# A change to a kernel

A Trainium2 kernel in Tile. Each change is traced through the code before it is run; then its result is given, and at the end why.

## The inputs

From the reference program:

~~~python
D_MODEL = 1024
BATCH = 1
SEQ = 2048
DEPTH = 1
DEC_BATCH = 8
DEC_SEQ = 4
PAST_LEN = 16384
PAGE_SIZE = 128
CHUNK = 128
A_WIDTH = D_MODEL // 2
A_GROUPS = 4
A_GDIM = A_WIDTH // A_GROUPS
POOL_WINDOWS = (2, 4, 8, 16)
B_GROUPS = len(POOL_WINDOWS)
B_WIDTH = D_MODEL // 4
B_GDIM = B_WIDTH // B_GROUPS
POOL_STATE = max(POOL_WINDOWS) - 1
MEM_LEN = 256
C_HEADS = 4
C_WIDTH = D_MODEL // 4
C_HEAD_DIM = C_WIDTH // C_HEADS
N_BRANCH = 3
D_IN = 2 * A_WIDTH + B_WIDTH + C_WIDTH + N_BRANCH * D_MODEL
D_FF = ((8 * D_MODEL // 3) + 127) // 128 * 128
CONV_W = 3
EPS = 1e-6
kernel_name = "hybrid_gmlp_pool_memxattn_decoder_step"
_drawn_inputs = setup_inputs
def setup_inputs(seed: int = 0) -> dict:
    key = jax.random.key(seed)
    ks = jax.random.split(key, 29)
    f32 = jnp.float32
    def nrm(k, shape, scale=1.0):
        return jax.random.normal(k, shape, f32) * scale
    def gain(k, shape):
        return 1.0 + 0.05 * jax.random.normal(k, shape, f32)
    L = DEPTH
    return {
        'x_prompt': nrm(ks[0], (BATCH, SEQ, D_MODEL)),
        'x_sample': nrm(ks[1], (DEC_BATCH, DEC_SEQ, D_MODEL)),
        'mem_prompt': nrm(ks[2], (BATCH, MEM_LEN, D_MODEL)),
        'cache_mem_k': nrm(ks[3], (L, DEC_BATCH, MEM_LEN, C_HEADS, C_HEAD_DIM)),
        'cache_mem_v': nrm(ks[4], (L, DEC_BATCH, MEM_LEN, C_HEADS, C_HEAD_DIM)),
        'state_pool': nrm(ks[5], (L, DEC_BATCH, POOL_STATE, B_WIDTH)),
        'state_conv': nrm(ks[6], (L, DEC_BATCH, CONV_W - 1, D_FF)),
        'norm_mix_pre': gain(ks[7], (L, D_MODEL)),
        'norm_mix_post': gain(ks[8], (L, D_MODEL)),
        'norm_ffn_pre': gain(ks[9], (L, D_MODEL)),
        'norm_ffn_post': gain(ks[10], (L, D_MODEL)),
        'w_in': nrm(ks[11], (L, D_MODEL, D_IN), D_MODEL ** -0.5),
        'b_gate': nrm(ks[12], (L, N_BRANCH * D_MODEL), 0.01),
        'gmlp_ln_g': gain(ks[13], (L, A_WIDTH)),
        'gmlp_ln_b': nrm(ks[14], (L, A_WIDTH), 0.01),
        'w_spatial': nrm(ks[15], (L, A_GROUPS, CHUNK, CHUNK), CHUNK ** -0.5),
        'b_spatial': gain(ks[16], (L, A_GROUPS, CHUNK)),
        'w_pool': nrm(ks[17], (L, B_GROUPS, B_GDIM, B_GDIM), B_GDIM ** -0.5),
        'pool_scale': gain(ks[18], (L, B_WIDTH)),
        'mem_norm': gain(ks[19], (L, D_MODEL)),
        'w_mem_kv': nrm(ks[20], (L, D_MODEL, 2 * C_WIDTH), D_MODEL ** -0.5),
        'w_branch_a': nrm(ks[21], (L, A_WIDTH, D_MODEL), A_WIDTH ** -0.5),
        'w_branch_b': nrm(ks[22], (L, B_WIDTH, D_MODEL), B_WIDTH ** -0.5),
        'w_branch_c': nrm(ks[23], (L, C_WIDTH, D_MODEL), C_WIDTH ** -0.5),
        'w_out': nrm(ks[24], (L, D_MODEL, D_MODEL), D_MODEL ** -0.5),
        'w_up': nrm(ks[25], (L, D_MODEL, 2 * D_FF), D_MODEL ** -0.5),
        'conv_w': nrm(ks[26], (L, CONV_W, D_FF), CONV_W ** -0.5),
        'conv_b': nrm(ks[27], (L, D_FF), 0.01),
        'w_down': nrm(ks[28], (L, D_FF, D_MODEL), D_FF ** -0.5),
    }
def setup_inputs(seed=0):
    import zlib
    import numpy as np
    out = dict(_drawn_inputs(seed))
    spreads = {}
    factors = {'b_gate': 8.0, 'gmlp_ln_b': 6.026, 'conv_b': 8.0}
    for name, (base, spread) in spreads.items():
        noise = np.random.default_rng([zlib.crc32(name.encode()), seed]).standard_normal(out[name].shape)
        drawn = base * np.exp(spread * noise) if base else spread * noise
        out[name] = __import__('jax').numpy.asarray(drawn.astype(out[name].dtype))
    for name, factor in factors.items():
        out[name] = (out[name] * factor).astype(out[name].dtype)
    return out
~~~

## The kernel

This version passes the check below. Parts that the changes do not touch are left out, as marked.

~~~python
from contextlib import ExitStack
from functools import partial
import concourse.bass as bass
import concourse.tile as tile
from concourse import mybir
from concourse.masks import make_identity
from concourse._compat import with_exitstack
F32 = mybir.dt.float32
F32R = mybir.dt.float32r
AF = mybir.ActivationFunctionType
ALU = mybir.AluOpType
AX = mybir.AxisListType
P = 128
D = 1024
SEQ = 2048
NB = 4
TB = 512
NTT = 4
NS = 32
SB = 1
AW = 512
BW = 256
M = 256
DFF = 2816
NF = DFF // P
EPS = 1e-6
PSTATE = 15
NTB = TB + NS
NFM = 2 * P + NS
FSB = 1024
GRP = 2
def subs_of(n):
    k = -(-n // 512)
    step = n // k
    return [(i * step, step) for i in range(k)]
@with_exitstack
def decoder_step(ctx: ExitStack, tc: tile.TileContext, A: dict, O: dict):
    nc = tc.nc
    V, S, G, T, DMA = nc.vector, nc.scalar, nc.gpsimd, nc.tensor, nc.sync
    PS = bass.MemoryType.PSUM
    ctx.enter_context(nc.allow_non_contiguous_dma(reason="weight column blocks"))
    perm = ctx.enter_context(tc.tile_pool(name="perm", bufs=1))
    big = ctx.enter_context(tc.tile_pool(name="big", bufs=6))
    rawp = ctx.enter_context(tc.tile_pool(name="rawp", bufs=2))
    ring = ctx.enter_context(tc.tile_pool(name="ring", bufs=3))
    stat = ctx.enter_context(tc.tile_pool(name="stat", bufs=4))
    w4 = ctx.enter_context(tc.tile_pool(name="w4", bufs=4))
    psm = ctx.enter_context(tc.tile_pool(name="psm", bufs=5, space=PS))
    pst = ctx.enter_context(tc.tile_pool(name="pst", bufs=3, space=PS))
    hdp = ctx.enter_context(tc.tile_pool(name="hdp", bufs=1, space=bass.MemoryType.DRAM))
    def mm():
        return psm.tile([P, 512], F32, name="mm", tag="mm")
    def tp():
        return pst.tile([P, 512], F32, name="tp", tag="tp")
    hd = [hdp.tile([P, D], F32, name=f"hd{i}") for i in range(SEQ // P)]
    hds = hdp.tile([NS, D], F32, name="hds")
    x2 = A["x_prompt"].rearrange("b t d -> (b t) d")
    xs2 = A["x_sample"].rearrange("b t d -> (b t) d")
    w_in = A["w_in"][0].rearrange("(k p) c -> p k c", p=P)
# ... lines 60 to 65 left out
    ident = perm.tile([P, P], F32, name="ident")
    make_identity(nc, ident)
    mhalf = perm.tile([P, 1], F32, name="mhalf")
    G.memset(mhalf, -0.5)
    def load_raw(*parts):
        r = rawp.tile([P, 2048], F32, name="raw", tag="raw")
        o = 0
        views = []
        for ap in parts:
            n = ap.shape[1] * ap.shape[2]
            v = r[:, o:o + n].rearrange("p (a b) -> p a b", a=ap.shape[1])
            DMA.dma_start(v, ap)
            views.append(v)
            o += n
        return r, views
    def split_unit(src):
        a, b = src.shape[1], src.shape[2]
        u = ring.tile([P, 2, 1024], F32R, name="u", tag="u")
        uv = u.rearrange("p s (a b) -> p s a b", a=a)
        S.copy(uv[:, 0], src)
        V.tensor_tensor(uv[:, 1], src, uv[:, 0].bitcast(F32), ALU.subtract)
        return uv
    def pair_units(ap):
        _, (v,) = load_raw(ap)
        return lambda i: split_unit(v[:, :, i * P:(i + 1) * P])
    def xk(halves, k, hl, c0, n):
        per = halves[0].shape[2]
        return halves[k // per][:, hl, k % per, c0:c0 + n]
    def mtile(ps, u, xT, c0, n, ks=range(8)):
        ks = list(ks)
        for i, k in enumerate(ks):
            T.matmul(ps, lhsT=u[:, 0, k], rhs=xk(xT, k, 0, c0, n), start=i == 0, stop=False)
            T.matmul(ps, lhsT=u[:, 0, k], rhs=xk(xT, k, 1, c0, n), start=False, stop=False)
            T.matmul(ps, lhsT=u[:, 1, k], rhs=xk(xT, k, 0, c0, n), start=False, stop=i == len(ks) - 1)
    def tok_mm(ps, lh, ll, wh, wl, first, last):
        T.matmul(ps, lhsT=lh, rhs=wh, start=first, stop=False)
        T.matmul(ps, lhsT=lh, rhs=wl, start=False, stop=False)
        T.matmul(ps, lhsT=ll, rhs=wh, start=False, stop=last)
    def rstd_of(ss, n, scale):
        r = stat.tile([P, 1], F32, name="rs", tag="rs")
        G.tensor_scalar(r[:n], ss, scale, EPS, ALU.mult, ALU.add)
        r2 = stat.tile([P, 1], F32, name="rs2", tag="rs2")
        G.tensor_tensor(r2[:n], r[:n], mhalf[:n], ALU.pow)
        return r2[:n]
    def row_bcast(pool, src, name, tag=None):
        t = pool.tile([P, src.shape[-1]], F32, name=name, tag=tag or name)
        DMA.dma_start(t, src.partition_broadcast(P) if len(src.shape) == 1 else src.broadcast_to([P, src.shape[-1]]))
        return t
    def row_rstd(y, n):
        ss2 = stat.tile([P, 2], F32, name="ss2", tag="ss2")
        for ch in range(2):
            jk = tp()
            S.activation(jk[:n], y[:, ch * 512:(ch + 1) * 512], AF.Square, accum_out=ss2[:n, ch:ch + 1])
        return rstd2(ss2, n)
    def rstd2(ss2, n):
        ss = stat.tile([P, 1], F32, name="ss", tag="ss")
        G.tensor_tensor(ss[:n], ss2[:n, 0:1], ss2[:n, 1:2], ALU.add)
        return rstd_of(ss[:n], n, 1.0 / D)
    def norm_transpose(src, n, grow, dst, c0, loaded=False):
        if loaded:
            xt = src
        else:
            xt = w4.tile([P, D], F32, name="xt", tag="w4")
            DMA.dma_start(xt[:n], src)
        r = row_rstd(xt[:n], n)
        V.scalar_tensor_tensor(xt[:n], xt[:n], r, grow[:n], ALU.mult, ALU.mult)
        per = dst[0].shape[2]
        for q in range(2):
            t = tp()
            for i in range(4):
                k = 4 * q + i
                T.transpose(t[:, i * n:(i + 1) * n], xt[:n, k * P:(k + 1) * P], ident[:n, :n])
            for h in range(4 // per):
                d = dst[(4 * q) // per + h]
                tv = t[:, h * per * n:(h + 1) * per * n].rearrange("p (k c) -> p k c", c=n)
                S.copy(d[:, 0, :, c0:c0 + n], tv)
                V.tensor_tensor(d[:, 1, :, c0:c0 + n], tv, d[:, 0, :, c0:c0 + n].bitcast(F32), ALU.subtract)
    def w3(ps, wh, wl, xh, xl, first, last):
        T.matmul(ps, lhsT=wh, rhs=xh, start=first, stop=False)
        T.matmul(ps, lhsT=wh, rhs=xl, start=False, stop=False)
        T.matmul(ps, lhsT=wl, rhs=xh, start=False, stop=last)
    def back_rows(fm, c0, n):
        rows = w4.tile([P, D], F32, name="rows", tag="w4")
        for q in range(2):
            t = tp()
            for i in range(4):
                T.transpose(t[:n, i * P:(i + 1) * P], fm[:, 4 * q + i, c0:c0 + n], ident)
            S.copy(rows[:n, q * 512:(q + 1) * 512], t[:n])
        return rows
    def finish(y, n, grow, rsrc, dst, eng, rr=None):
        if rr is None:
            rr = w4.tile([P, D], F32, name="rr", tag="w4")
        DMA.dma_start(rr[:n], rsrc)
        r = row_rstd(y, n)
        V.scalar_tensor_tensor(y, y, r, grow[:n], ALU.mult, ALU.mult)
        eng.tensor_tensor(y, y, rr[:n], ALU.add)
        DMA.dma_start(dst, y)
    vecs = perm.tile([P, 114], F32, name="vecs")
    vb = perm.tile([P, 24], F32, name="vb")
    carry = perm.tile([P, 2, NF], F32, name="carry")
    G.memset(carry, 0.0)
    scT = perm.tile([P, 16, NF], F32, name="scT")
    def stage_h(s):
        fpre = row_bcast(w4, A["norm_ffn_pre"], "fpre", tag="w4")
        hT = [big.tile([P, 2, 2, FSB + NS], F32R, name="hT", tag="half") for _ in range(4)]
        for ti in range(FSB // P):
            norm_transpose(hd[s * (FSB // P) + ti], P, fpre, hT, ti * P)
        if s == 1:
            norm_transpose(hds, NS, fpre, hT, FSB)
        return hT
    with ExitStack() as mctx:
        mc = mctx.enter_context(tc.tile_pool(name="mc", bufs=1, reuse_waits="tile"))
        w2 = mctx.enter_context(tc.tile_pool(name="w2", bufs=10, reuse_waits="tile"))
        ep = mctx.enter_context(tc.tile_pool(name="ep", bufs=1, reuse_waits="tile"))
        kT = mc.tile([P, 2, 2, M], F32R, name="kT")
        Vm = mc.tile([P, 2, M], F32, name="Vm")
        def new_half():
            return big.tile([P, 2, 4, NTB], F32R, name="half", tag="half")
        def stage_x(b):
            xT = [new_half(), new_half()]
            for tt in range(NTT):
                r0 = b * TB + tt * P
                norm_transpose(x_first if r0 == 0 else x2[r0:r0 + P], P, pre_row, xT, tt * P, r0 == 0)
            if b == SB:
                norm_transpose(xs2, NS, pre_row, xT, TB)
            return xT
        C = {}
        def stage_consts():
            vl = w4.tile([P, D], F32, name="vl", tag="w4")
            DMA.dma_start(vl[0:24, 0:P], A["b_gate"][0].rearrange("(r p) -> r p", p=P))
            DMA.dma_start(vl[24:90, 0:P], A["conv_w"][0].rearrange("k (f p) -> (k f) p", p=P))
            DMA.dma_start(vl[90:112, 0:P], A["conv_b"][0].rearrange("(r p) -> r p", p=P))
            DMA.dma_start(vl[112:114, 0:P], A["pool_scale"][0].rearrange("(r p) -> r p", p=P))
            t = tp()
            T.transpose(t[:, 0:114], vl[:114, 0:P], ident[:114, :114])
            V.tensor_copy(vecs, t[:, 0:114])
            V.tensor_scalar(vb, t[:, 0:24], 0.5, None, ALU.mult)
            st = A["state_conv"].rearrange("l b j (f p) -> (l b j f) p", p=P)
            sl_ = w4.tile([P, D], F32, name="stc", tag="w4")
            t = tp()
            for i, (r0, rn) in enumerate(((0, 128), (128, 128), (256, 96))):
                DMA.dma_start(sl_[:rn, i * P:(i + 1) * P], st[r0:r0 + rn])
                T.transpose(t[:, r0:r0 + rn], sl_[:rn, i * P:(i + 1) * P], ident[:rn, :rn])
            V.tensor_copy(scT.rearrange("p r f -> p (r f)"), t[:, 0:352])
            lng = row_bcast(mc, A["gmlp_ln_g"], "lng")
            lnb = row_bcast(mc, A["gmlp_ln_b"], "lnb")
            bsp = mc.tile([P, 4, P], F32, name="bsp")
            DMA.dma_start(bsp, A["b_spatial"].rearrange("o g t -> o (g t)").broadcast_to([P, 4 * P]).rearrange("p (g t) -> p g t", g=4))
            wsT = mc.tile([P, 4, P], F32, name="wsT")
            wsn = w4.tile([P, D], F32, name="wsn", tag="w4")
            wv = wsn[:, 0:512].rearrange("p (g s) -> p g s", g=4)
            DMA.dma_start(wv, A["w_spatial"][0].rearrange("g t s -> t g s"))
            G.affine_select(out=wv, in_=wv, compare_op=ALU.is_ge, fill=0.0, base=0,
                            pattern=[[0, 4], [-1, P]], channel_multiplier=1)
            t = tp()
            for g in range(4):
                T.transpose(t[:, g * P:(g + 1) * P], wv[:, g], ident)
            V.tensor_copy(wsT.rearrange("p g t -> p (g t)"), t)
            wbd = mc.tile([NS, 4, NS], F32, name="wbd")
            wbn = w4.tile([P, D], F32, name="wbn", tag="w4")
            wbv = wbn[:NS, 0:4 * NS].rearrange("p (g s) -> p g s", g=4)
            G.memset(wbv, 0.0)
            for b in range(8):
                DMA.dma_start(wbv[4 * b:4 * b + 4, :, 4 * b:4 * b + 4],
                              A["w_spatial"][0][:, 0:4, 0:4].rearrange("g t s -> t g s"))
            G.affine_select(out=wbv, in_=wbv, compare_op=ALU.is_ge, fill=0.0, base=0,
                            pattern=[[0, 4], [-1, NS]], channel_multiplier=1)
            t = tp()
            for g in range(4):
                T.transpose(t[:NS, g * NS:(g + 1) * NS], wbv[:, g], ident[:NS, :NS])
            V.tensor_copy(wbd.rearrange("p g t -> p (g t)"), t[:NS, 0:4 * NS])
            wpb = mc.tile([P, 2, P], F32, name="wpb")
            G.memset(wpb, 0.0)
            for g in range(4):
                r = (g % 2) * 64
                DMA.dma_start(wpb[r:r + 64, g // 2, r:r + 64], A["w_pool"][0, g])
            icnt = mc.tile([P, 2, PSTATE], F32, name="icnt")
            DMA.dma_start(icnt, A["icnt"])
            hal = mc.tile([P, 2, PSTATE], F32, name="hal")
            G.memset(hal, 0.0)
            post_row = row_bcast(mc, A["norm_mix_post"], "post_row")
            C.update(lng=lng, lnb=lnb, bsp=bsp, wsT=wsT, wbd=wbd, wpb=wpb, icnt=icnt, hal=hal, post_row=post_row)
        def stage_mem():
            mrow = row_bcast(w4, A["mem_norm"], "mrow", tag="w4")
            memT = big.tile([P, 8, M], F32, name="memT", tag="half")
            for mt in range(2):
                xn = w4.tile([P, D], F32, name="xt", tag="w4")
# ... lines 253 to 273 left out
            km = w4.tile([P, D], F32, name="km", tag="w4")
# ... lines 275 to 287 left out
        def win3(ap, nb):
            return ap.rearrange("p (b l) -> p b l", b=nb)
        def pool_mean(E, i, nb, L, out, first):
            def w2v():
                s = w2.tile([P, NTB], F32, name="s", tag="w2")
                return win3(s[:, 0:nb * L], nb)
            Tn = L - PSTATE
            s = w2v()
            if i == 0:
                V.tensor_tensor(s[:, :, 13:L], E[:, :, 13:L], E[:, :, 12:L - 1], ALU.add)
                s2 = w2v()
                V.tensor_tensor(s2[64:, :, 15:L], s[64:, :, 15:L], s[64:, :, 13:L - 2], ALU.add)
                lo, hi, wl, wh = s, s2, 2, 4
            else:
                V.tensor_tensor(s[:, :, 1:L], E[:, :, 1:L], E[:, :, 0:L - 1], ALU.add)
                s4 = w2v()
                V.tensor_tensor(s4[:, :, 3:L], s[:, :, 3:L], s[:, :, 1:L - 2], ALU.add)
                s8 = s
                V.tensor_tensor(s8[:, :, 7:L], s4[:, :, 7:L], s4[:, :, 3:L - 4], ALU.add)
                V.tensor_tensor(s4[64:, :, 15:L], s8[64:, :, 15:L], s8[64:, :, 7:L - 8], ALU.add)
                lo, hi, wl, wh = s8, s4, 8, 16
            for (a, z, sw, w) in ((0, 64, lo, wl), (64, P, hi, wh)):
                V.scalar_tensor_tensor(out[a:z], sw[a:z, :, 15:L], 1.0 / w, E[a:z, :, 15:L],
                                       ALU.mult, ALU.subtract)
                if first:
                    V.tensor_tensor(out[a:z, 0, 0:15], sw[a:z, 0, 15:30], C["icnt"][a:z, i], ALU.mult)
                    V.tensor_tensor(out[a:z, 0, 0:15], out[a:z, 0, 0:15], E[a:z, 0, 15:30], ALU.subtract)
        def mixer(b, xT):
            smp = b == SB
            n_all = NTB if smp else TB
            subs = subs_of(n_all)
            tts = [(tt * P, P) for tt in range(NTT)] + ([(TB, NS)] if smp else [])
            psv = [mm() for _ in tts]
            for kh in range(2):
                _, (wr,) = load_raw(w_in[:, 4 * kh:4 * kh + 4, AW:2 * AW])
                for kq in range(2):
                    u = split_unit(wr[:, 2 * kq:2 * kq + 2])
                    for ti, (c0, n) in enumerate(tts):
                        for k in range(2):
                            kk = 4 * kh + 2 * kq + k
                            tok_mm(psv[ti][:n], xk(xT, kk, 0, c0, n), xk(xT, kk, 1, c0, n),
                                   u[:, 0, k], u[:, 1, k], kk == 0, kk == 7)
            if b == 0:
                stage_consts()
            vns = []
            for ti, (c0, n) in enumerate(tts):
                vg = w2.tile([P, NTB], F32, name="vg", tag="w2")
                vv = vg[:n, 0:AW]
                S.activation(vv, psv[ti][:n], AF.Gelu_apprx_tanh)
                bs = stat.tile([P, 6], F32, name="bs", tag="bs")
                V.bn_stats(bs[:n], vv)
                ba = stat.tile([P, 2], F32, name="ba", tag="ba")
                V.bn_aggr(ba[:n], bs[:n])
                r = rstd_of(ba[:n, 1:2], n, 1.0)
                V.scalar_tensor_tensor(vv, vv, ba[:n, 0:1], C["lng"][:n], ALU.subtract, ALU.mult)
                V.scalar_tensor_tensor(vv, vv, r, C["lnb"][:n], ALU.mult, ALU.add)
                vns.append(vg)
                if c0 == TB:
                    DMA.dma_start(O["new_gmlp_v"].rearrange("l b t c -> (l b t) c"), vv)
            brA, brB = new_half(), new_half()
            pu = pair_units(w_in[:, :, 2 * AW:2 * AW + BW])
            pooled = []
            if smp:
                spn = w4.tile([P, D], F32, name="spn", tag="w4")
                DMA.dma_start(spn[:120, 0:BW], A["state_pool"].rearrange("l b s c -> (l b s) c"))
                DMA.dma_start(O["new_pool_sample"][0][:, 0:11], A["state_pool"][0][:, 4:15])
                nps = w4.tile([P, D], F32, name="nps", tag="w4")
            if b == NB - 1:
                npp = w4.tile([P, D], F32, name="npp", tag="w4")
            for i in range(2):
                u = pu(i)
                E = w2.tile([P, NTB], F32, name="E", tag="w2")[:, 0:PSTATE + TB]
                V.tensor_copy(E[:, 0:PSTATE], C["hal"][:, i])
                if smp:
                    Es = ep.tile([P, 8 * 19], F32, name="Es")
# ... lines 363 to 366 left out
                for (c0, n) in subs:
                    ps = mm()
                    mtile(ps[:, :n], u, xT, c0, n)
                    e = min(c0 + n, TB)
                    S.copy(E[:, PSTATE + c0:PSTATE + e], ps[:, 0:e - c0])
                    if smp and e < c0 + n:
                        V.tensor_copy(Es3[:, :, 15:19], win3(ps[:, e - c0:n], 8))
                V.tensor_copy(C["hal"][:, i], E[:, TB:TB + PSTATE])
                po = w2.tile([P, NTB], F32, name="po", tag="w2")
                pool_mean(win3(E, 1), i, 1, PSTATE + TB, win3(po[:, 0:TB], 1), b == 0)
                if smp:
                    pool_mean(Es3, i, 8, 19, win3(po[:, TB:NTB], 8), False)
                    t = tp()
                    sc = w2.tile([P, NTB], F32, name="sc", tag="w2")
# ... lines 381 to 400 left out
            qq = big.tile([P, 2, 2, NTB], F32R, name="qq", tag="half")
            qT = []
            if smp:
                sw = big.tile([P, 4352], F32, name="sw", tag="half")
# ... lines 405 to 424 left out
            for ti in range(NTT):
# ... lines 426 to 433 left out
                nm = stat.tile([P, 2, 2], F32, name="nm", tag="nm")
                sm = stat.tile([P, 4], F32, name="sm", tag="sm")
                pr = w4.tile([P, 4, M], F32, name="pr", tag="w4")
# ... lines 437 to 445 left out
                pT = w4.tile([P, 4, 2, P], F32, name="pT", tag="w4")
# ... lines 447 to 465 left out
            for gp in range(2):
                pu = pair_units(w_in[:, :, gp * 256:gp * 256 + 256])
                for gi in range(2):
                    g = 2 * gp + gi
                    u = pu(gi)
                    ug = w2.tile([P, NTB], F32, name="ug", tag="w2")
# ... lines 472 to 479 left out
                    av = w2.tile([P, NTB], F32, name="av", tag="w2")
# ... lines 481 to 496 left out
            for jp in range(4):
                c = slice(jp * 256, jp * 256 + 256)
                gates = {}
                for i in range(3):
                    pu = pair_units(w_in[:, :, 1536 + i * D + jp * 256:1536 + i * D + jp * 256 + 256])
                    for jj in range(2):
                        j = 2 * jp + jj
                        u = pu(jj)
                        gt = w2.tile([P, NTB], F32, name="gt", tag="w2")
                        for (c0, n) in subs:
                            ps = mm()
                            mtile(ps[:, :n], u, xT, c0, n)
                            S.activation(gt[:, c0:c0 + n], ps[:, :n], AF.Tanh,
                                         bias=vb[:, i * 8 + j:i * 8 + j + 1], scale=0.5)
                        gates[i, jj] = gt
                r, _ = load_raw(w_a[:, :, c], w_b[:, :, c], w_c[:, :, c])
                rv = r.rearrange("p (k c) -> p k c", k=8)
                for jj in range(2):
# ... lines 515 to 517 left out
                    for (c0, n) in subs:
                        for gt, ks in ((g0, range(4)), (g1, range(4, 6)), (g2, range(6, 8))):
                            ps = mm()
                            mtile(ps[:, :n], u, [brA, brB], c0, n, ks)
                            V.scalar_tensor_tensor(gt[:, c0:c0 + n], gt[:, c0:c0 + n], 1.0, ps[:, :n],
                                                   ALU.add, ALU.mult)
                    V.tensor_tensor(g0[:, 0:n_all], g0[:, 0:n_all], g1[:, 0:n_all], ALU.add)
                    V.tensor_tensor(g0[:, 0:n_all], g0[:, 0:n_all], g2[:, 0:n_all], ALU.add)
                    hi = mg[j // 4][:, 0, j % 4, 0:n_all]
                    S.activation(hi, g0[:, 0:n_all], AF.Copy, scale=0.5)
                    V.scalar_tensor_tensor(mg[j // 4][:, 1, j % 4, 0:n_all], g0[:, 0:n_all], 0.5,
                                           hi.bitcast(F32), ALU.mult, ALU.subtract)
            return mg
        def outproj(b, mg):
            smp = b == SB
            nt = NTT - 2 if smp else NTT
            if b < NB - 1:
                mix = big.tile([P, 4352], F32, name="mix", tag="half")
                mixv = [[mix[:, ti * D + ch * 512:ti * D + (ch + 1) * 512] for ti in range(nt)] for ch in range(2)]
            else:
                mixv = [[w2.tile([P, NTB], F32, name="mixh", tag="w2")[:, 0:512] for _ in range(nt)] for _ in range(2)]
            if smp:
                mixF = mix[:, 2 * D:2 * D + 8 * NFM].rearrange("p (m c) -> p m c", m=8)
            ss2 = [stat.tile([P, 2], F32, name="ss2", tag="ss2") for _ in range(nt)]
            for ch in range(2):
                pso = [mm() for _ in range(nt)]
                if smp:
                    psf = [mm(), mm(), mm(), tp()]
                for kh in range(2):
                    _, (wr,) = load_raw(w_out[:, 4 * kh:4 * kh + 4, ch * 512:(ch + 1) * 512])
                    for kq in range(2):
                        u = split_unit(wr[:, 2 * kq:2 * kq + 2])
                        for k in range(2):
                            kk = 4 * kh + 2 * kq + k
                            for ti in range(nt):
                                tok_mm(pso[ti], xk(mg, kk, 0, ti * P, P), xk(mg, kk, 1, ti * P, P),
                                       u[:, 0, k], u[:, 1, k], kk == 0, kk == 7)
                            if smp:
                                for m in range(4):
                                    w3(psf[m][:, 0:NFM], u[:, 0, k, m * P:(m + 1) * P], u[:, 1, k, m * P:(m + 1) * P],
                                       xk(mg, kk, 0, 2 * P, NFM), xk(mg, kk, 1, 2 * P, NFM), kk == 0, kk == 7)
                for ti in range(nt):
                    S.activation(mixv[ch][ti], pso[ti], AF.Square, accum_out=ss2[ti][:, ch:ch + 1])
                    S.copy(mixv[ch][ti], pso[ti])
                if smp:
                    for m in range(4):
                        (V.tensor_copy if m % 2 else S.copy)(mixF[:, 4 * ch + m], psf[m][:, 0:NFM])
            for ti in range(nt):
                xr = w4.tile([P, D], F32, name="xr", tag="w4")
                DMA.dma_start(xr, x2[b * TB + ti * P:b * TB + (ti + 1) * P])
                r = rstd2(ss2[ti], P)
                for ch in range(2):
                    m_, cs = mixv[ch][ti], slice(ch * 512, (ch + 1) * 512)
                    V.scalar_tensor_tensor(m_, m_, r, C["post_row"][:, cs], ALU.mult, ALU.mult)
                    V.tensor_tensor(m_, m_, xr[:, cs], ALU.add)
                    DMA.dma_start(hd[b * NTT + ti][:, cs], m_)
            if smp:
                for g, n in ((0, P), (1, P), (2, NS)):
                    r0 = b * TB + (2 + g) * P
                    mS = back_rows(mixF, g * P, n)
                    finish(mS[:n], n, C["post_row"], x2[r0:r0 + P] if n == P else xs2,
                           hd[b * NTT + 2 + g] if n == P else hds, V)
        def sample_attn(sw, brB):
            ck = A["cache_mem_k"][0].rearrange("b (a p) h d -> b p a (h d)", p=P)
# ... lines 582 to 597 left out
            nm = stat.tile([P, 1], F32, name="nm1", tag="nm1")
            sm = stat.tile([P, 1], F32, name="sm1", tag="sm1")
            V.tensor_reduce(nm, sc[:, 0:M], AX.X, ALU.max, negate=True)
            S.activation(pr, sc[:, 0:M], AF.Exp, bias=nm, accum_out=sm)
            V.reciprocal(sm, sm)
            V.tensor_scalar(pr, pr, sm, None, ALU.mult)
            t = tp()
            for mt in range(2):
# ... lines 606 to 617 left out
            for hp in range(2):
                for hh in range(2):
                    sl = slice(64 * hh, 64 * hh + 64)
                    hi = win3(brB[sl, 0, 2 + hp, TB:NTB], 8)
                    lo = win3(brB[sl, 1, 2 + hp, TB:NTB], 8)
                    S.copy(hi, aov[sl, :, hp, hh])
                    V.tensor_tensor(lo, aov[sl, :, hp, hh], hi.bitcast(F32), ALU.subtract)
        x_first = w4.tile([P, D], F32, name="xt", tag="w4")
        DMA.dma_start(x_first, x2[0:P])
        pre_row = row_bcast(mc, A["norm_mix_pre"], "pre_row")
        xT_next = stage_x(0)
        for b in range(NB):
            xT = xT_next
            mg = mixer(b, xT)
            if b + 1 < NB:
                xT_next = stage_x(b + 1)
            else:
                hT0 = stage_h(0)
            outproj(b, mg)
    with ExitStack() as fctx:
        fc = fctx.enter_context(tc.tile_pool(name="fc", bufs=1, reuse_waits="tile"))
        ap_ = fctx.enter_context(tc.tile_pool(name="ap", bufs=6, reuse_waits="tile"))
        cp = fctx.enter_context(tc.tile_pool(name="cp", bufs=1, reuse_waits="tile"))
        fpost = row_bcast(fc, A["norm_ffn_post"], "fpost")
        def cw(k, f):
            return vecs[:, 24 + k * NF + f:25 + k * NF + f]
        def conv_out():
            cf = scT.rearrange("p r f -> p (r f)")
            o2 = O["new_conv_sample"].rearrange("l b j (f p) -> (l b j f) p", p=P)
            t = tp()
            ob = w4.tile([P, D], F32, name="ob", tag="w4")
            for i, (r0, rn) in enumerate(((0, 128), (128, 128), (256, 96))):
                T.transpose(t[:rn, i * P:(i + 1) * P], cf[:, r0:r0 + rn], ident)
                V.tensor_copy(ob[:rn, i * P:(i + 1) * P], t[:rn, i * P:(i + 1) * P])
                DMA.dma_start(o2[r0:r0 + rn], ob[:rn, i * P:(i + 1) * P])
            T.transpose(t[:2 * NF, 3 * P:4 * P], carry.rearrange("p j f -> p (j f)"), ident)
            V.tensor_copy(ob[:2 * NF, 3 * P:4 * P], t[:2 * NF, 3 * P:4 * P])
            DMA.dma_start(O["new_conv_prompt"].rearrange("l b j (f p) -> (l b j f) p", p=P),
                          ob[:2 * NF, 3 * P:4 * P])
        def ffn(s, hT, pending):
            smp = s == 1
            n_all = FSB + NS if smp else FSB
            subs = subs_of(n_all)
            ntt = FSB // P
            tts = [(i * P, P) for i in range(ntt)] + ([(FSB, NS)] if smp else [])
            Yb = [big.tile([P, 4352], F32, name="Y", tag="half") for _ in range(2)]
            nt = ntt - 2 if smp else ntt
            Y = [Yb[ti // 4][:, (ti % 4) * D:(ti % 4 + 1) * D] for ti in range(nt)]
            if smp:
                Yf = Yb[1][:, 2 * D:2 * D + 8 * NFM].rearrange("p (m c) -> p m c", m=8)
            ng = NF // GRP
            def up(gidx):
                c = gidx * GRP * P
                gu = pair_units(w_up[:, :, c:c + 256])
                uu = pair_units(w_up[:, :, DFF + c:DFF + c + 256])
                acts = []
                for jj in range(GRP):
                    f = gidx * GRP + jj
                    gE = cp.tile([P, 2 + FSB], F32, name="gE", tag="gE")
                    V.tensor_copy(gE[:, 0:2], carry[:, :, f])
                    if smp:
                        gS = cp.tile([P, 8, 6], F32, name="gS", tag="gS")
                        V.tensor_copy(gS[:, :, 0:2], scT[:, :, f].rearrange("p (b j) -> p b j", j=2))
                    u = gu(jj)
                    for (c0, n) in subs:
                        ps = mm()
                        mtile(ps[:, :n], u, hT, c0, n)
                        e = min(c0 + n, FSB)
                        S.copy(gE[:, 2 + c0:2 + e], ps[:, 0:e - c0])
                        if e < c0 + n:
                            S.copy(gS[:, :, 2:6], win3(ps[:, e - c0:n], 8))
                    V.tensor_copy(carry[:, :, f], gE[:, FSB:FSB + 2])
                    d = cp.tile([P, FSB + NS], F32, name="d", tag="d", bufs=2)
                    V.tensor_scalar(d[:, 0:FSB], gE[:, 0:FSB], cw(0, f), None, ALU.mult)
                    for k in (1, 2):
                        V.scalar_tensor_tensor(d[:, 0:FSB], gE[:, k:k + FSB], cw(k, f), d[:, 0:FSB], ALU.mult, ALU.add)
                    if smp:
                        ds = win3(d[:, FSB:FSB + NS], 8)
                        V.tensor_copy(scT[:, :, f].rearrange("p (b j) -> p b j", j=2), gS[:, :, 4:6])
                        V.tensor_scalar(ds, gS[:, :, 0:4], cw(0, f), None, ALU.mult)
                        for k in (1, 2):
                            V.scalar_tensor_tensor(ds, gS[:, :, k:k + 4], cw(k, f), ds, ALU.mult, ALU.add)
                    S.activation(d[:, 0:n_all], d[:, 0:n_all], AF.Gelu_apprx_tanh, bias=vecs[:, 90 + f:91 + f])
                    u = uu(jj)
                    for (c0, n) in subs:
                        ps = mm()
                        mtile(ps[:, :n], u, hT, c0, n)
                        V.tensor_tensor(d[:, c0:c0 + n], d[:, c0:c0 + n], ps[:, :n], ALU.mult)
                    ah = ap_.tile([P, FSB + NS], F32R, name="ah", tag="a")
                    al = ap_.tile([P, FSB + NS], F32R, name="al", tag="a")
                    S.copy(ah[:, 0:n_all], d[:, 0:n_all])
                    V.tensor_tensor(al[:, 0:n_all], d[:, 0:n_all], ah[:, 0:n_all].bitcast(F32), ALU.subtract)
                    acts.append((ah, al))
                return acts
            def down(gidx, acts):
                _, (wr,) = load_raw(w_down[:, gidx * GRP:(gidx + 1) * GRP])
                us = [split_unit(wr[:, j:j + 1]) for j in range(GRP)]
                def put(yd, ps):
                    if gidx == 0:
                        S.copy(yd, ps)
                    else:
                        V.tensor_tensor(yd, yd, ps, ALU.add)
                last = gidx == ng - 1
                if smp:
                    for m in range(8):
                        ps = mm()
                        for j in range(GRP):
                            ah, al = acts[j]
                            mc_ = slice(m * P, (m + 1) * P)
                            w3(ps[:, 0:NFM], us[j][:, 0, 0, mc_], us[j][:, 1, 0, mc_],
                               ah[:, nt * P:n_all], al[:, nt * P:n_all], j == 0, j == GRP - 1)
                        put(Yf[:, m], ps[:, 0:NFM])
                    if last:
                        for g, n in ((0, P), (1, P), (2, NS)):
                            r0 = s * FSB + (nt + g) * P
                            yr = back_rows(Yf, g * P, n)
                            finish(yr[:n], n, fpost, hd[s * ntt + nt + g] if n == P else hds,
                                   O["y_prompt"][0, r0:r0 + P] if n == P else O["y_sample"].rearrange("b t d -> (b t) d"), G)
                for ti in range(nt):
                    for ch in range(2):
                        ps = mm()
                        cc = slice(ch * 512, (ch + 1) * 512)
                        for j in range(GRP):
                            ah, al = acts[j]
                            tok_mm(ps, ah[:, ti * P:(ti + 1) * P], al[:, ti * P:(ti + 1) * P],
                                   us[j][:, 0, 0, cc], us[j][:, 1, 0, cc], j == 0, j == GRP - 1)
                        put(Y[ti][:, cc], ps)
                    if last:
                        r0 = s * FSB + ti * P
                        fin = partial(finish, Y[ti], P, fpost, hd[s * ntt + ti], O["y_prompt"][0, r0:r0 + P],
                                      G if smp and ti < 3 else V,
                                      ap_.tile([P, FSB + NS], F32, name="rra", tag="a")[:, 0:D] if smp and ti in (4, 5) else None)
                        if s + 1 < SEQ // FSB:
                            later.append(fin)
                        else:
                            fin()
            later = []
            prev = up(0)
            for fin in pending:
                fin()
            for gidx in range(1, ng):
                cur = up(gidx)
                if gidx == ng - 1:
                    hT_next = stage_h(s + 1) if s + 1 < SEQ // FSB else None
                    if smp:
                        conv_out()
                down(gidx - 1, prev)
                prev = cur
            down(ng - 1, prev)
            return hT_next, later
        hT, pending = hT0, []
        for s in range(SEQ // FSB):
            hT, pending = ffn(s, hT, pending)
_INS = ["x_prompt", "x_sample", "mem_prompt", "cache_mem_k", "cache_mem_v", "state_pool", "state_conv",
        "norm_mix_pre", "norm_mix_post", "norm_ffn_pre", "norm_ffn_post", "w_in", "b_gate", "gmlp_ln_g",
        "gmlp_ln_b", "w_spatial", "b_spatial", "w_pool", "pool_scale", "mem_norm", "w_mem_kv", "w_branch_a",
        "w_branch_b", "w_branch_c", "w_out", "w_up", "conv_w", "conv_b", "w_down"]
_OUTS = [("y_prompt", (1, 2048, 1024)), ("y_sample", (8, 4, 1024)), ("new_mem_k", (1, 1, 256, 4, 64)),
# ... lines 776 to 778 left out
def kernel(**inputs):
    import numpy as _np
    import concourse.bacc as _bacc
    from concourse.bass_utils import run_bass_kernel_spmd as _run
    nc = _bacc.Bacc("TRN2", target_bir_lowering=False, num_devices=1)
    arrays, ins, outs = {}, {}, {}
    for name in _INS:
        a = _np.ascontiguousarray(inputs[name])
        arrays[f"in_{name}"] = a
        ins[name] = nc.dram_tensor(f"in_{name}", a.shape, mybir.dt.from_np(a.dtype), kind="ExternalInput").ap()
# ... lines 789 to 793 left out
    ins["icnt"] = nc.dram_tensor("icnt", icnt.shape, F32, kind="ExternalInput").ap()
    for name, shape in _OUTS:
        outs[name] = nc.dram_tensor(f"out_{name}", shape, F32, kind="ExternalOutput").ap()
# ... lines 797 to 801 left out
~~~

## The check

Each version is built for the chip and then run in the instruction-level simulator with its race detector on. The run must end, and the outputs must be finite and agree with the reference within bounds. A version can fail by a data race, a semaphore race, a deadlock, NaN or inf, wrong values, a read of memory that it has not written, or a refusal by the build. The simulator fills memory that was never written with NaN and refuses most reads of bytes that still belong to an earlier tile. Tile gives a tile its slot at its first write; tiles of one tag take their slots in the order in which the code first writes them, while other ready work may be reordered; a deadlock over slots is found when the kernel is built. The race detector takes semaphore waits and drains, with what follows from them, as order. Queue order serves between TensorE's matmuls and transposes, except in the row-tile case below; on another engine it does not order a compute instruction's write after an earlier compute instruction's read, whatever the distance. It also counts as data races, when nothing orders them, two engines on one PSUM bank and 32-partition quadrant, reads included; two matmuls from different row tiles of one tiling mode into one bank and quadrant; and two Pool instructions in which different Q7 cores both read or both write the same 16 partitions, the cores being counted from each operand's start partition. A wait on an engine's compute instruction covers its earlier compute instructions. Most reads of SBUF or PSUM bytes last written under another tensor's name are refused, padding included.

## Change 1, to the kernel above

~~~diff
--- before.py
+++ after.py
@@ -101,9 +101,9 @@
         T.matmul(ps, lhsT=lh, rhs=wh, start=first, stop=False)
         T.matmul(ps, lhsT=lh, rhs=wl, start=False, stop=False)
         T.matmul(ps, lhsT=ll, rhs=wh, start=False, stop=last)
-    def rstd_of(ss, n, scale):
+    def rstd_of(ms, n, more=0.0):
         r = stat.tile([P, 1], F32, name="rs", tag="rs")
-        G.tensor_scalar(r[:n], ss, scale, EPS, ALU.mult, ALU.add)
+        G.tensor_scalar(r[:n], ms, more, EPS, ALU.add, ALU.add)
         r2 = stat.tile([P, 1], F32, name="rs2", tag="rs2")
         G.tensor_tensor(r2[:n], r[:n], mhalf[:n], ALU.pow)
         return r2[:n]
@@ -115,20 +115,20 @@
         ss2 = stat.tile([P, 2], F32, name="ss2", tag="ss2")
         for ch in range(2):
             jk = tp()
-            S.activation(jk[:n], y[:, ch * 512:(ch + 1) * 512], AF.Square, accum_out=ss2[:n, ch:ch + 1])
+            S.activation(jk[:n], y[:, ch * 512:(ch + 1) * 512], AF.Square, scale=D ** -0.5,
+                         accum_out=ss2[:n, ch:ch + 1])
         return rstd2(ss2, n)
     def rstd2(ss2, n):
-        ss = stat.tile([P, 1], F32, name="ss", tag="ss")
-        G.tensor_tensor(ss[:n], ss2[:n, 0:1], ss2[:n, 1:2], ALU.add)
-        return rstd_of(ss[:n], n, 1.0 / D)
-    def norm_transpose(src, n, grow, dst, c0, loaded=False):
-        if loaded:
-            xt = src
-        else:
+        return rstd_of(ss2[:n, 0:1], n, ss2[:n, 1:2])
+    def norm_rows(src, n, grow, loaded=None):
+        xt = loaded
+        if xt is None:
             xt = w4.tile([P, D], F32, name="xt", tag="w4")
             DMA.dma_start(xt[:n], src)
         r = row_rstd(xt[:n], n)
         V.scalar_tensor_tensor(xt[:n], xt[:n], r, grow[:n], ALU.mult, ALU.mult)
+        return xt
+    def to_features(xt, n, dst, c0):
         per = dst[0].shape[2]
         for q in range(2):
             t = tp()
@@ -140,6 +140,19 @@
                 tv = t[:, h * per * n:(h + 1) * per * n].rearrange("p (k c) -> p k c", c=n)
                 S.copy(d[:, 0, :, c0:c0 + n], tv)
                 V.tensor_tensor(d[:, 1, :, c0:c0 + n], tv, d[:, 0, :, c0:c0 + n].bitcast(F32), ALU.subtract)
+    def norm_steps(items, grow, dst, ahead):
+        q = []
+        for src, n, c0, loaded in items:
+            q.append((norm_rows(src, n, grow, loaded), n, c0))
+            if len(q) > ahead:
+                xt, n_, c_ = q.pop(0)
+                to_features(xt, n_, dst, c_)
+                yield
+            elif len(q) == ahead:
+                yield
+        for xt, n_, c_ in q:
+            to_features(xt, n_, dst, c_)
+            yield
     def w3(ps, wh, wl, xh, xl, first, last):
         T.matmul(ps, lhsT=wh, rhs=xh, start=first, stop=False)
         T.matmul(ps, lhsT=wh, rhs=xl, start=False, stop=False)
@@ -168,11 +181,10 @@
     def stage_h(s):
         fpre = row_bcast(w4, A["norm_ffn_pre"], "fpre", tag="w4")
         hT = [big.tile([P, 2, 2, FSB + NS], F32R, name="hT", tag="half") for _ in range(4)]
-        for ti in range(FSB // P):
-            norm_transpose(hd[s * (FSB // P) + ti], P, fpre, hT, ti * P)
+        items = [(hd[s * (FSB // P) + ti], P, ti * P, None) for ti in range(FSB // P)]
         if s == 1:
-            norm_transpose(hds, NS, fpre, hT, FSB)
-        return hT
+            items.append((hds, NS, FSB, None))
+        return hT, norm_steps(items, fpre, hT, 2)
     with ExitStack() as mctx:
         mc = mctx.enter_context(tc.tile_pool(name="mc", bufs=1, reuse_waits="tile"))
         w2 = mctx.enter_context(tc.tile_pool(name="w2", bufs=10, reuse_waits="tile"))
@@ -183,12 +195,11 @@
             return big.tile([P, 2, 4, NTB], F32R, name="half", tag="half")
         def stage_x(b):
             xT = [new_half(), new_half()]
-            for tt in range(NTT):
-                r0 = b * TB + tt * P
-                norm_transpose(x_first if r0 == 0 else x2[r0:r0 + P], P, pre_row, xT, tt * P, r0 == 0)
+            items = [(x2[b * TB + tt * P:b * TB + (tt + 1) * P], P, tt * P, x_first if b + tt == 0 else None)
+                     for tt in range(NTT)]
             if b == SB:
-                norm_transpose(xs2, NS, pre_row, xT, TB)
-            return xT
+                items.append((xs2, NS, TB, None))
+            return xT, norm_steps(items, pre_row, xT, 2 if b else 0)
         C = {}
         def stage_consts():
             vl = w4.tile([P, D], F32, name="vl", tag="w4")
@@ -319,7 +330,7 @@
             tts = [(tt * P, P) for tt in range(NTT)] + ([(TB, NS)] if smp else [])
             psv = [mm() for _ in tts]
             for kh in range(2):
-                _, (wr,) = load_raw(w_in[:, 4 * kh:4 * kh + 4, AW:2 * AW])
+                _, (wr,) = v_first if b + kh == 0 else load_raw(w_in[:, 4 * kh:4 * kh + 4, AW:2 * AW])
                 for kq in range(2):
                     u = split_unit(wr[:, 2 * kq:2 * kq + 2])
                     for ti, (c0, n) in enumerate(tts):
@@ -338,7 +349,7 @@
                 V.bn_stats(bs[:n], vv)
                 ba = stat.tile([P, 2], F32, name="ba", tag="ba")
                 V.bn_aggr(ba[:n], bs[:n])
-                r = rstd_of(ba[:n, 1:2], n, 1.0)
+                r = rstd_of(ba[:n, 1:2], n)
                 V.scalar_tensor_tensor(vv, vv, ba[:n, 0:1], C["lng"][:n], ALU.subtract, ALU.mult)
                 V.scalar_tensor_tensor(vv, vv, r, C["lnb"][:n], ALU.mult, ALU.add)
                 vns.append(vg)
@@ -528,7 +539,7 @@
                     V.scalar_tensor_tensor(mg[j // 4][:, 1, j % 4, 0:n_all], g0[:, 0:n_all], 0.5,
                                            hi.bitcast(F32), ALU.mult, ALU.subtract)
             return mg
-        def outproj(b, mg):
+        def outproj(b, mg, steps):
             smp = b == SB
             nt = NTT - 2 if smp else NTT
             if b < NB - 1:
@@ -540,6 +551,9 @@
                 mixF = mix[:, 2 * D:2 * D + 8 * NFM].rearrange("p (m c) -> p m c", m=8)
             ss2 = [stat.tile([P, 2], F32, name="ss2", tag="ss2") for _ in range(nt)]
             for ch in range(2):
+                if smp:
+                    for _ in range(4):
+                        next(steps, None)
                 pso = [mm() for _ in range(nt)]
                 if smp:
                     psf = [mm(), mm(), mm(), tp()]
@@ -556,12 +570,17 @@
                                 for m in range(4):
                                     w3(psf[m][:, 0:NFM], u[:, 0, k, m * P:(m + 1) * P], u[:, 1, k, m * P:(m + 1) * P],
                                        xk(mg, kk, 0, 2 * P, NFM), xk(mg, kk, 1, 2 * P, NFM), kk == 0, kk == 7)
+                        if not smp:
+                            next(steps, None)
                 for ti in range(nt):
-                    S.activation(mixv[ch][ti], pso[ti], AF.Square, accum_out=ss2[ti][:, ch:ch + 1])
+                    S.activation(mixv[ch][ti], pso[ti], AF.Square, scale=D ** -0.5,
+                                 accum_out=ss2[ti][:, ch:ch + 1])
                     S.copy(mixv[ch][ti], pso[ti])
                 if smp:
                     for m in range(4):
                         (V.tensor_copy if m % 2 else S.copy)(mixF[:, 4 * ch + m], psf[m][:, 0:NFM])
+            for _ in steps:
+                pass
             for ti in range(nt):
                 xr = w4.tile([P, D], F32, name="xr", tag="w4")
                 DMA.dma_start(xr, x2[b * TB + ti * P:b * TB + (ti + 1) * P])
@@ -625,15 +644,18 @@
         x_first = w4.tile([P, D], F32, name="xt", tag="w4")
         DMA.dma_start(x_first, x2[0:P])
         pre_row = row_bcast(mc, A["norm_mix_pre"], "pre_row")
-        xT_next = stage_x(0)
+        v_first = load_raw(w_in[:, 0:4, AW:2 * AW])
+        xT_next, steps = stage_x(0)
+        for _ in steps:
+            pass
         for b in range(NB):
             xT = xT_next
             mg = mixer(b, xT)
             if b + 1 < NB:
-                xT_next = stage_x(b + 1)
+                xT_next, steps = stage_x(b + 1)
             else:
-                hT0 = stage_h(0)
-            outproj(b, mg)
+                hT0, steps = stage_h(0)
+            outproj(b, mg, steps)
     with ExitStack() as fctx:
         fc = fctx.enter_context(tc.tile_pool(name="fc", bufs=1, reuse_waits="tile"))
         ap_ = fctx.enter_context(tc.tile_pool(name="ap", bufs=6, reuse_waits="tile"))
@@ -709,7 +731,7 @@
                     V.tensor_tensor(al[:, 0:n_all], d[:, 0:n_all], ah[:, 0:n_all].bitcast(F32), ALU.subtract)
                     acts.append((ah, al))
                 return acts
-            def down(gidx, acts):
+            def down(gidx, acts, steps):
                 _, (wr,) = load_raw(w_down[:, gidx * GRP:(gidx + 1) * GRP])
                 us = [split_unit(wr[:, j:j + 1]) for j in range(GRP)]
                 def put(yd, ps):
@@ -742,6 +764,7 @@
                             tok_mm(ps, ah[:, ti * P:(ti + 1) * P], al[:, ti * P:(ti + 1) * P],
                                    us[j][:, 0, 0, cc], us[j][:, 1, 0, cc], j == 0, j == GRP - 1)
                         put(Y[ti][:, cc], ps)
+                    next(steps, None)
                     if last:
                         r0 = s * FSB + ti * P
                         fin = partial(finish, Y[ti], P, fpost, hd[s * ntt + ti], O["y_prompt"][0, r0:r0 + P],
@@ -751,19 +774,22 @@
                             later.append(fin)
                         else:
                             fin()
-            later = []
+            later, hT_next, steps = [], None, iter(())
             prev = up(0)
             for fin in pending:
                 fin()
             for gidx in range(1, ng):
                 cur = up(gidx)
                 if gidx == ng - 1:
-                    hT_next = stage_h(s + 1) if s + 1 < SEQ // FSB else None
+                    if s + 1 < SEQ // FSB:
+                        hT_next, steps = stage_h(s + 1)
                     if smp:
                         conv_out()
-                down(gidx - 1, prev)
+                down(gidx - 1, prev, steps)
                 prev = cur
-            down(ng - 1, prev)
+            down(ng - 1, prev, steps)
+            for _ in steps:
+                pass
             return hT_next, later
         hT, pending = hT0, []
         for s in range(SEQ // FSB):
~~~

### Trace

1. The diff, hunk by hunk.
 - `rstd_of(ms, n, more=0.0)`: the Pool `tensor_scalar` now adds `more`, then EPS. It touches stat tags `rs` and `rs2`.
 - `row_rstd`/`rstd2`: Square takes `scale=D ** -0.5`. Stat tag `ss` is gone, and `ss2` is read directly by `rstd_of`.
 - `norm_transpose` splits into `norm_rows` (w4 `xt`, `ss2`, `rs`, `rs2`, pst `jk`) and `to_features` (pst `t`, `dst`).
 - `norm_steps`: a generator that runs rows `ahead` of the transposes.
 - `stage_h` and `stage_x` return the destination tiles and a generator.
 - `mixer`: `v_first` replaces one `load_raw` (rawp, 2 slots). The `rstd_of` call drops its 1.0.
 - `outproj`: `next(steps, None)` goes inside the ch/kh/kq loops, a drain goes after them, and Square is scaled.
 - Top level: `v_first` is loaded early, and stage 0 is drained at once.
 - `down`/`ffn`: steps advance once per `ti`, with a drain at the end.

2. Is the arithmetic kept? D ** -0.5 is 1/32, exact. Square of x/32 accumulates to sum(x²)/1024 over the two halves, and `tensor_scalar` adds the halves and then EPS. The variance path computes var + 0.0 + EPS. The Trainium skill gives ACTIVATE as `func(scale * in + bias)`, which covers the scale. The values are the same up to rounding.

3. Is the new operand sound? `more` is `ss2[:n, 1:2]`, an SBUF `[n, 1]` fp32 column beside an immediate EPS. Output, input and scalar start at partition 0, so each Q7 core reads its own 16 partitions. Both columns are written by the two `accum_out` activations under the name `ss2` before the read. No PSUM operand goes to Pool. Whether Pool takes a pointer scalar is not stated outright, and no printed line speaks against it.

4. Does `v_first` unpack and hold? `load_raw` returns `(r, views)` with one view, so `_, (wr,) = v_first` fits. It holds one of two raw slots until kh=0 of b=0. Stage 0 uses no raw, and kh=1 takes the other slot. That closes.

5. The generator by hand, ahead=2. The first `next` runs rows 0 and 1 and yields on `len(q) == ahead`. The second runs row 2, then features 0. The k-th (k ≥ 2) runs row k and features k-2 while rows remain. With ahead=0 each item is popped at once, so the stage 0 drain equals the old loop.

6. w4, 4 slots: stage_h holds `fpre` plus at most three `xt` (row 2 is loaded before features 0). That is exactly 4. Row 3 needs the slot of row 0, which is free after its transposes, earlier in code. In `outproj` the `xr` tiles come after the drain. In `ffn` with s=0, `finish` calls are deferred to `later`, and `conv_out` runs only for s=1, when steps are empty. No cycle here.

7. big, 6 slots: b=0 has mg 2, next xT 2 and mix 1, so 5. At b=3 there are mg 2 and hT 4, so 6, since mix uses w2 there. In `ffn` s=0, hT(0) 4 and Y 2 fill the pool. hT(1) is first written in `down`, after `cur = up(10)` has issued the last reads of hT(0). That closes.

8. PSUM: `outproj` without smp holds 4 of 5 mm tiles, and steps use the separate 3 tp slots, each released by reads that follow. With smp the steps run before `psf[3] = tp()` is first written in that ch, and its evacuation precedes the next steps. That closes.

9. stat tag `ss2`, bufs=4. `outproj` makes `ss2 = [stat.tile(...) for _ in range(nt)]` in the same tag as `row_rstd`. With nt=4 these are first written by the Square at the end of ch=0 and last read by `r = rstd2(ss2[ti], P)`, after ch=1 and after the drain. From the end of ch=0 they hold all 4 slots. Does any step run a `row_rstd` in ch=1?
 - b=0: stage_x(1) has 5 items. Four `next` in ch=0 run rows 0-1, 2, 3, 4. None is left for ch=1.
 - b=1: nt=2, 4 items, rows done by the third `next` before ch=0. None is left.
 - b=2: 4 items, done by the third `next`. None is left.
 - b=3: stage_h(0) has 8 items (FSB/P = 8). ch=0 runs rows 0 to 4; ch=1 must run rows 5, 6 and 7.

10. At b=3, smp is false, so nt=4. After ch=0 the four `ss2[ti]` fill the tag. The first `next` of ch=1 runs row 5, whose Square needs a fifth `ss2`. No slot can come free before some `rstd2(ss2[ti])` reads its tile.

11. Could reordering let that `rstd2` go first? The ch=1 matmuls and the Squares into the held `ss2[ti]` do not depend on row 5, so they may proceed. But `rstd2` writes a tile of tag `rs`, and tiles of one tag are first written in code order. Row 5's `rs` comes earlier in code than the one in `rstd2(ss2[0], P)`, and row 5's `rs` reads row 5's `ss2`. So row 5's `ss2` waits for the release of `ss2[0]`; that release waits for the `rs` of `outproj`; that waits for row 5's `rs`; that waits for row 5's `ss2`. The cycle is closed on every schedule. In the earlier form all of `stage_h(0)` ran before the first `ss2[ti]` was written, so the tag never needed five.

12. Remaining place: the `ffn` steps of s=0. 9 items: rows through 8 by the eighth `next` of down(9), the rest in down(10). No long-held `ss2` exists there, and `hd[8..15]` and `hds` were written in `outproj`. That closes.

13. Weighing: arithmetic, w4, big, PSUM and raw close on printed lines. Lines left out, stage_mem among them, do not bear on the `ss2` count at b=3. The one fault is certain from slot counts: five live `ss2` tiles against 4 slots, with the release behind the drain. The forecast is a slot deadlock found while the kernel is being built, at the last `outproj`.

Verdict before the run: it deadlocks (chance of passing: 4 in 100).

### Result

The version deadlocked.

~~~text
DeadlockException: Deadlock detected!
Tile xt_10458 (needed by I-10459, InstDMACopy from kernel.py::127) is waiting for a slot of tag 'w4' of pool 'w4' (bufs=4); all of that tag's slots are held by fpre_10112, xt_10273, xt_10330, xt_10401.
Tile ss2_10403 (needed by I-10405, InstActivation from kernel.py::118) is waiting for a slot of tag 'ss2' (without tag= or offset=, a tile's tag is its name) of pool 'stat' (bufs=4); all of that tag's slots are held by ss2_10126, ss2_10127, ss2_10128, ss2_10129.
Tile u_10871 (needed by I-10872, InstTensorCopy from kernel.py::85) is waiting for a slot of tag 'u' (without tag= or offset=, a tile's tag is its name) of pool 'ring' (bufs=3); all of that tag's slots are held by u_10688, u_10749, u_10810.
Tile raw_10932 (needed by I-10933, InstDMACopy from kernel.py::77) is waiting for a slot of tag 'raw' (without tag= or offset=, a tile's tag is its name) of pool 'rawp' (bufs=2); all of that tag's slots are held by raw_10684, raw_10930.
If the tiles on a line above must be live at the same time, raise bufs= for their tag or give some of them another tag.
  line 823, in kernel: with tile.TileContext(nc) as tc:
~~~

## Trying a fix

Steps 9 to 11 found this fault. The last `outproj` holds `ss2_10126` to `ss2_10129`; `ss2_10403` belongs to row 5, whose `xt_10401` is held while `xt_10458` waits. The `u` and `raw` lines are the following `up` stages, waiting for the unfinished `hT`. A separate tag supplies the missing slots.

~~~diff
--- before.py
+++ after.py
@@ -550,5 +550,5 @@
             if smp:
                 mixF = mix[:, 2 * D:2 * D + 8 * NFM].rearrange("p (m c) -> p m c", m=8)
-            ss2 = [stat.tile([P, 2], F32, name="ss2", tag="ss2") for _ in range(nt)]
+            ss2 = [stat.tile([P, 2], F32, name="sso", tag="sso") for _ in range(nt)]
             for ch in range(2):
                 if smp:
~~~

The four long-held tiles get the four slots of `sso`, and each `row_rstd` tile in `ss2` is released by its own Pool read, so row 5 proceeds and the drain ends. The new tag has the shape and count of slots of `ss2`; the removed tag `ss` gives space back. At most four `w4` tiles are live in the steps. Remaining risks are the Pool pointer scalar and an ordering fault that the deadlock hid; both look small. Chance of passing: 88 in 100.

The patched version passed the check.

The run confirms that a tag of its own for the long-held list ends the deadlock, and that no second fault was hidden behind it; the patched version was not run on a chip. The patch cures the fault. It adds no order and gives up no overlap and no part of the change, only four small slots in `stat`. Raising `bufs` for the shared tag would be another place, by the slot count, but no run tried it.

## Why change 1 failed

The stated rule decides the case: tiles of one tag are first written in code order, and a tile waits while every slot of its tag is held. `stat` has `bufs=4`, so the list in `outproj` fills the tag whenever nt is 4. Before the change `stage_h(0)` ran wholly before `outproj`, so its rows had released their slots in turn before the list was first written.

On a chip. The build stops while the instructions are being ordered, so no program exists and nothing reaches a chip.

The trace in hindsight. The forecast was right. Step 9 decided it by counting rows per `next`, and step 11 ruled out a rescue by reordering.

One clause of step 8 is loose: "each released by reads that follow" fits the transposes' `t`, but `jk` is never read, and its slot is released after the Square that writes it.

The pass of the patched version, which keeps these parts, settles step 3's doubt about a pointer scalar on Pool for the simulator, and bears out the counts of steps 7, 8 and 12. Step 7's two `mg` tiles rest on an allocation among the lines left out.

To carry over. When a helper's calls are moved in between the first write and the last read of a list of tiles, check whether the helper takes tiles of the same tag, and count the live tiles against bufs in every block where such a call falls while the list is held.
